# A change to a kernel

A Trainium2 kernel in Tile. Each change is traced through the code before it is run; then its result is given, and at the end why.

## The inputs

From the reference program:

~~~python
D_MODEL = 2048
BATCH = 1
SEQ = 256
DEPTH = 1
CHUNK = 64
Q_BLOCK = 128
EPS = 1e-6
SB_HEADS = 4
HEAD_DIM = 128
SB_WIDTH = SB_HEADS * HEAD_DIM
FOX_HEADS = 4
FOX_WIDTH = FOX_HEADS * HEAD_DIM
SSM_HEAD_DIM = 64
SSM_HEADS = 16
SSM_INNER = SSM_HEADS * SSM_HEAD_DIM
SSM_GROUPS = 2
SSM_STATE = 128
CONV_WIDTH = 4
SSM_CONV_DIM = SSM_INNER + 2 * SSM_GROUPS * SSM_STATE
N_BRANCH = 3
IN_PROJ_SIZES = (SB_WIDTH, SB_WIDTH, SB_WIDTH,
                 FOX_WIDTH, FOX_WIDTH, FOX_WIDTH, FOX_HEADS,
                 SSM_INNER, SSM_CONV_DIM, SSM_HEADS,
                 N_BRANCH * D_MODEL)
IN_PROJ_WIDTH = sum(IN_PROJ_SIZES)
N_EXPERTS = 16
N_EXPERT_GROUPS = 4
EXPERTS_PER_GROUP = N_EXPERTS // N_EXPERT_GROUPS
TOPK_GROUPS = 1
TOP_K = 2
D_FF_EXPERT = 1024
kernel_name = 'hybrid_sb_fox_ssd_moe_encoder'
~~~

The reference program's inputs, by name, type and shape:

~~~text
x: float32 [1, 256, 2048]
c: float32 [1, 2048]
w_ada: float32 [1, 2048, 12288]
b_ada: float32 [1, 12288]
g_norm_mix: float32 [1, 2048]
w_in: float32 [1, 2048, 11796]
b_fgate: float32 [1, 4]
g_q_fox: float32 [1, 128]
g_k_fox: float32 [1, 128]
conv_w: float32 [1, 4, 1536]
conv_b: float32 [1, 1536]
dt_bias: float32 [1, 16]
a_log: float32 [1, 16]
d_skip: float32 [1, 16]
g_ssm_norm: float32 [1, 1024]
w_branch_sb: float32 [1, 512, 2048]
w_branch_fox: float32 [1, 512, 2048]
w_branch_ssm: float32 [1, 1024, 2048]
w_out: float32 [1, 2048, 2048]
g_norm_ffn: float32 [1, 2048]
w_router: float32 [2048, 16]
b_router: float32 [16]
w_e_gate: float32 [1, 16, 2048, 1024]
w_e_up: float32 [1, 16, 2048, 1024]
w_e_down: float32 [1, 16, 1024, 2048]
~~~

## The kernel

This version passes the check below. Parts that the changes do not touch are left out, as marked.

~~~python
import math
from contextlib import ExitStack, contextmanager, nullcontext
import concourse.bass as bass
import concourse.tile as tile
from concourse import mybir
from concourse.masks import make_identity
from concourse._compat import with_exitstack
F32 = mybir.dt.float32
F32R = mybir.dt.float32r
BF16 = mybir.dt.bfloat16
U32 = mybir.dt.uint32
I32 = mybir.dt.int32
AF = mybir.ActivationFunctionType
ALU = mybir.AluOpType
AX = mybir.AxisListType
PSUM = bass.MemoryType.PSUM
DRAM = bass.MemoryType.DRAM
P = 128
D = 2048
KD = D // P
S = 256
NT = S // P
EPS = 1e-6
NH = 4
SSM_H = 16
SSM_I = 1024
CONV = 1536
NE = 16
FF = 1024
CAP = 64
C_SBQ, C_SBK, C_SBV = 0, 512, 1024
C_FXQ, C_FXK, C_FXV, C_FXF = 1536, 2048, 2560, 3072
C_Z, C_XBC, C_DT, C_GATE = 3076, 4100, 5636, 5652
SCALE = 128 ** -0.5
NEG = -1.0e30
ADA1 = 1.1
ADA2 = 0.85
NAT = 3
ROT2 = 12
GR = ((0, 4), (4, 8), (8, 16))
MODN = (2, 2, 4, 4, 4)
MODR = (1.0, 1.2)
NRAWC = 3
NRAW2 = 2
NRAWB = 1
WG0 = (2, 3, 4, 5)
NEARLY = 3
WG1 = (3, 7, 11, 15)
WD1 = (3, 7)
WG = (3, 7, 11, 15)
WD = ()
NLATE = 14
WG2 = (3, 7, 11, 15)
WD2 = (3, 7)
WT = ()
NRAW = 6
@with_exitstack
def kernel_body(
    ctx: ExitStack,
    tc: tile.TileContext,
    x, c, w_ada, b_ada, g_norm_mix, w_in, b_fgate, g_q_fox, g_k_fox, conv_w, conv_b,
    dt_bias, a_log, d_skip, g_ssm_norm, w_branch_sb, w_branch_fox, w_branch_ssm, w_out,
    g_norm_ffn, w_router, b_router, w_e_gate, w_e_up, w_e_down, out,
):
    nc = tc.nc
    act, dve, pool, pe, sp = nc.scalar, nc.vector, nc.gpsimd, nc.tensor, nc.sync
    ctx.enter_context(nc.allow_non_contiguous_dma(reason="rows of weight chunks, broadcast rows"))
    x_v = x[0].rearrange("(t p) d -> p t d", p=P)
    out_v = out[0].rearrange("(t p) d -> p t d", p=P)
    w_ada_v = w_ada[0].rearrange("(k p) n -> p k n", p=P)
    w_in_v = w_in[0].rearrange("(k p) n -> p k n", p=P)
    def open_pool(**kw):
        st = ctx.enter_context(ExitStack())
        return st, st.enter_context(tc.tile_pool(**kw))
    const = ctx.enter_context(tc.tile_pool(name="const", bufs=1, side="left"))
    wraw = ctx.enter_context(tc.tile_pool(name="wraw", bufs=NRAW, side="left"))
    wspl = ctx.enter_context(tc.tile_pool(name="wspl", bufs=3, side="left"))
# ... lines 78 to 80 left out
    ident = const.tile([P, P], F32)
    make_identity(nc, ident)
    ones = const.tile([P, P], F32)
    dve.memset(ones, 1.0)
    def tri(name, op, on, scale=1, width=P, dt=F32, pl=None):
        t = (pl or ui).tile([P, width], dt, name=name)
        pool.memset(t, on)
        pool.affine_select(out=t[:, 0:P], in_=t[:, 0:P], pattern=[[scale, P]], compare_op=op,
                           fill=0.0, base=0, channel_multiplier=-scale)
        return t
# ... lines 91 to 93 left out
    nones = ui.tile([P, P], F32)
    dve.memset(nones, -1.0)
    ogt = ui.tile([P, 2 * P], F32)
    dve.memset(ogt[:, 0:P], 1.0)
    dve.tensor_copy(ogt[:, P:2 * P], gt)
    negm = ui.tile([P, P], F32)
# ... lines 100 to 102 left out
    R_GS, R_CB, R_CW, R_GQ, R_GK = 32, 40, 52, 100, 101
    crow = pre.tile([KD, P], F32)
    sp.dma_start(out=crow, in_=c[0].rearrange("(k p) -> k p", p=P))
    rows = pre.tile([P, 2, P], F32)
    dve.memset(rows, 0.0)
    act.dma_start(out=rows[0:2 * KD, 1, :], in_=b_ada[0, 0:2 * D].rearrange("(k p) -> k p", p=P))
    act.dma_start(out=rows[2 * KD:3 * KD, 1, :], in_=g_norm_mix[0].rearrange("(k p) -> k p", p=P))
    for r0, src in ((R_GS, g_ssm_norm), (R_CB, conv_b),
                    (R_GQ, g_q_fox), (R_GK, g_k_fox)):
        n = src.shape[1] // P
        pool.dma_start(out=rows[r0:r0 + n, 0, :], in_=src[0].rearrange("(k p) -> k p", p=P))
    pool.dma_start(out=rows[R_CW:R_CW + 48, 0, :],
                  in_=conv_w[0].rearrange("w (k p) -> (w k) p", p=P))
    colt = ui.tile([P, 2, P], F32)
    cols = colt[:, 0, :]
    def bcast_row(name, src, n):
        t = const.tile([P, n], F32, name=name)
        pool.dma_start(out=t, in_=src.rearrange("(o n) -> o n", o=1).to_broadcast([P, n]))
        return t
# ... lines 122 to 126 left out
    iota = const.tile([P, 2 * CAP], F32)
    pool.iota(iota.rearrange("p (a s) -> p a s", s=CAP), pattern=[[0, 2], [1, CAP]], base=1,
              channel_multiplier=0, allow_small_or_imprecise_dtypes=True)
    ecnt = const.tile([P, NE], F32)
    pool.iota(ecnt, pattern=[[-1, NE]], base=NE, channel_multiplier=0,
              allow_small_or_imprecise_dtypes=True)
    id2 = const.tile([P, P], F32)
    for i in range(2):
        dve.tensor_tensor(id2[:, i * CAP:(i + 1) * CAP], ident[:, 0:CAP], ident[:, CAP:P], op=ALU.add)
    modT = const.tile([P, 2, KD], F32)
    badT = colt[:, 1, 0:2 * KD].rearrange("p (v k) -> p v k", k=KD)
    g1T = colt[:, 1, 2 * KD:3 * KD]
    cs = const.tile([P, KD], F32)
    scl_m = const.tile([P, KD], F32)
    dram = ctx.enter_context(tc.tile_pool(name="dram", bufs=1, space=DRAM))
    sumd = dram.tile([4, D], F32)
    rowd = dram.tile([4, D], F32)
    lately = [None] * 3
    @contextmanager
    def behind_lately():
        with tc.issue_after(lately[0].ins), tc.issue_after(lately[1].ins), tc.issue_after(lately[2].ins):
            yield
    def split_w(raw, n=1024):
        h = wspl.tile([P, 1024], F32R, name="wH")
        lately[0] = act.copy(h[:, 0:n], raw)
        l = wspl.tile([P, 1024], F32R, name="wL")
        lately[1] = dve.tensor_tensor(l[:, 0:n], raw, h[:, 0:n].bitcast(F32), op=ALU.subtract)
        return h, l
    def split_to(h, l, src):
        act.copy(h, src)
        dve.tensor_tensor(l, src, h.bitcast(F32), op=ALU.subtract)
    def rsqrt(p, name, ms, n):
        v = p.tile([P, n], F32, name=name + "_v")
        rsqrt.first = dve.tensor_scalar(v, ms, EPS, None, op0=ALU.add)
        r = p.tile([P, n], F32, name=name + "_r")
        rsqrt.root = act.activation(r, v, AF.Sqrt)
        dve.reciprocal(r, r)
        u = p.tile([P, n], F32, name=name + "_u")
        dve.tensor_tensor(u, r, r, op=ALU.mult)
        dve.tensor_tensor(u, u, v, op=ALU.mult)
        dve.tensor_scalar(u, u, -0.5, 1.5, op0=ALU.mult, op1=ALU.add)
        dve.tensor_tensor(r, r, u, op=ALU.mult)
        return r
    rot = [[wraw] * NRAW, 0]
    def raw_tile(pl=None):
        if pl is None:
            pl = rot[0][rot[1] % len(rot[0])]
            rot[1] += 1
        t = pl.tile([P, 2048], F32, name="wr")
        return t
    def load_w(view, k0, nk, c0, cn, pl=None):
        t = raw_tile(pl)
        v = t[:, 0:nk * cn].rearrange("p (k n) -> p k n", n=cn)
        sp.dma_start(out=v, in_=view[:, k0:k0 + nk, c0:c0 + cn])
        return t
    mxp, mx_pool = open_pool(name="mxp", bufs=2, space=PSUM)
# ... lines 183 to 186 left out
    def mx():
        pl = mx_pools[nmx[0] % len(mx_pools)]
        nmx[0] += 1
        t = pl.tile([P, 512], F32, name="mx")
        return t
# ... lines 192 to 194 left out
    def cols_prep(i):
        ps = mx()
        pe.transpose(ps[:, 0:P], rows[:, i, :], ident)
        dve.tensor_copy(colt[:, i, :], ps[:, 0:P])
    cols_prep(1)
    def ada_cols(c0, cn, acc, pl, behind):
        step = 1024 // cn
        nb, b0 = cn // P, c0 // P
# ... lines 203 to 230 left out
    def ada_rest():
        for v in (2, 4, 3, 5):
            for q in range(2):
                ac = ad.tile([P, 1024], F32, name="acc_r", bufs=2)
# ... lines 235 to 244 left out
                for i in range(2):
                    red = ad.tile([P, 512], F32, name="red")
# ... lines 247 to 250 left out
            mr = ad.tile([KD, 3, P], F32, name="red")
# ... lines 252 to 261 left out
    def ada_need(*vs):
        while not ada_have.issuperset(vs):
            next(ada_step.gen, 0)
    class Every:
        def __init__(self, gen):
            self.gen, self.t = gen, 0.0
        def __call__(self, n):
            self.t += n
            while self.t >= 1 and next(self.gen, 0) != 0:
                self.t -= 1
    ada_step = Every(ada_rest())
    def mm_tok(ps, xH, xL, kx, wH, wL, first, last, ts=range(NT)):
        for t in ts:
            o = ps[t] if isinstance(ps, list) else ps[:, t, :]
            a, b = xH[:, kx, t * P:(t + 1) * P], xL[:, kx, t * P:(t + 1) * P]
            pe.matmul(o, lhsT=a, rhs=wH, start=first, stop=False)
            pe.matmul(o, lhsT=a, rhs=wL, start=False, stop=False)
            lately[2] = pe.matmul(o, lhsT=b, rhs=wH, start=False, stop=last)
    def mm_ch(ps, nb, xH, xL, kx, wH, wL, first, last):
        for b in range(nb):
            o = ps[:, b, :]
            a, l = wH[:, b * P:(b + 1) * P], wL[:, b * P:(b + 1) * P]
            pe.matmul(o, lhsT=a, rhs=xH[:, kx, :], start=first and b % 2 == 0, stop=False,
                      skip_group_check=True)
            pe.matmul(o, lhsT=a, rhs=xL[:, kx, :], start=False, stop=False, skip_group_check=True)
            pe.matmul(o, lhsT=l, rhs=xH[:, kx, :], start=False, stop=last, skip_group_check=True)
    def as_mode(ps, mode):
        return ps if mode == "tok" else ps.rearrange("p t (b s) -> p (t b) s", s=S)
    def mm_part(pv, mode, raw, k0, nk, xH, xL, kfirst, klast):
        for h0 in range(0, nk, 2):
            wH, wL = split_w(raw[:, h0 * 512:(h0 + 2) * 512])
            for j in range(2):
                k = k0 + h0 + j
                a, l = wH[:, j * 512:(j + 1) * 512], wL[:, j * 512:(j + 1) * 512]
                if mode == "tok":
                    mm_tok(pv, xH, xL, k, a, l, k == kfirst, k == klast)
                else:
                    mm_ch(pv, 4, xH, xL, k, a, l, k == kfirst, k == klast)
    def mm_full(pv, mode, raw, k0, nk, xT, kfirst, klast):
        for j in range(nk):
            k = k0 + j
            w = raw[:, j * 512:(j + 1) * 512]
            if mode == "tok":
                for t in range(NT):
                    pe.matmul(pv[:, t, :], lhsT=xT[:, k, t * P:(t + 1) * P], rhs=w, start=k == kfirst,
                              stop=k == klast)
            else:
                for b in range(4):
                    pe.matmul(pv[:, b, :], lhsT=w[:, b * P:(b + 1) * P], rhs=xT[:, k, :],
                              start=k == kfirst and b % 2 == 0, stop=k == klast, skip_group_check=True)
    def dn_tile(pl):
        t = pl.tile([P, 2, 512], F32, name="dn")
        return t
    def project(view, ks, c0, mode, xH, xL, ada):
        pv = as_mode(dn_tile(dn_pool), mode)
        for k0 in range(ks[0], ks[1], 4):
            nk = min(4, ks[1] - k0)
            raw = load_w(view, k0, nk, c0, 512)
            mm_part(pv, mode, raw, k0, nk, xH, xL, ks[0], ks[1] - 1)
            ada()
        return pv
    hH = h_pool.tile([P, KD, S], F32R)
    hL = h_pool.tile([P, KD, S], F32R)
# ... lines 325 to 327 left out
    U = ui.tile([P, 12, S + 4], F32)
    z = ui.tile([P, NT, SSM_I], F32)
    pool.memset(U[:, :, 0:4], 0.0)
    fqT = fi.tile([P, NH, S], F32)
    fkT = fi.tile([P, NH, S], F32)
    fv = fi.tile([P, NT, 512], F32)
    qT = si.tile([P, NH, S], F32)
    kT = si.tile([P, NH, S], F32)
    v = si.tile([P, NT, 512], F32)
# ... lines 337 to 340 left out
    yT = pre.tile([P, KD, S], F32)
    def evac(dst, pv, g):
        if g == 0:
            act.copy(dst, pv)
        else:
            dve.tensor_tensor(dst, pv, dst, op=ALU.add)
    def modulation():
        k0 = 0
        for n in MODN:
            acc = pre.tile([P, 2, n * P], F32, name="acc", bufs=2)
# ... lines 351 to 360 left out
    xt = [araw.tile([P, D], F32, name="wr") for _ in range(NT)]
    for t in range(NT):
        sp.dma_start(out=xt[t], in_=x_v[:, t, :])
    msx = pre.tile([P, NT], F32)
# ... lines 365 to 373 left out
    for k2 in range(KD // 2):
        ps = mx()
# ... lines 376 to 384 left out
        tiles = [as_mode(dn_tile(pl), m) for pl, (_, m, _) in zip((dn_pool, dn_pool, ea_pool), set_sb)]
# ... lines 386 to 398 left out
        for pv, (_, _, dst) in zip(tiles, set_sb):
            evac(dst, pv, g)
    def other_set(g, st, ada):
        for c0, m, dst in st:
            evac(dst, project(w_in_v, GR[g], c0, m, hH, hL, ada), g)
    def proj(c0, mode, ada):
        return project(w_in_v, (0, KD), c0, mode, hH, hL, ada)
    mod_step = Every(mods)
    NG = len(GR)
# ... lines 408 to 420 left out
    def out_tiles(n, k):
        op, out_pool = open_pool(name="out" + n, bufs=1, side="right")
        outps.append(op)
        oH[n] = out_pool.tile([P, k, S], F32R, name="oH" + n)
        oL[n] = out_pool.tile([P, k, S], F32R, name="oL" + n)
    out_tiles("sb", 4)
    sbp, sb = open_pool(name="sbp", bufs=1, side="right")
    Z = sb.tile([P, NH, 384], F32)
    sp_ = sb.tile([P, NH, 384], F32)
    ls = sb.tile([P, NH, 384], F32)
    for h in range(NH):
        ps = mx()
# ... lines 433 to 440 left out
    def keep_past(t3):
        for c0 in (0, S):
            pool.affine_select(out=t3[:, :, c0:c0 + P], in_=t3[:, :, c0:c0 + P],
                               pattern=[[0, NH], [1, P]], compare_op=ALU.is_gt, fill=0.0,
                               base=0, channel_multiplier=-1)
    keep_past(Z)
    for h in range(NH):
        ps = mx()
# ... lines 449 to 454 left out
    def weighted_values(name, wT, vt):
        for h in range(NH):
            ps = mx()
            pe.matmul(ps[:, 0:S], lhsT=vt[:, 0, h * P:(h + 1) * P], rhs=wT[:, h, 0:S],
                      start=True, stop=False)
            pe.matmul(ps[:, P:S], lhsT=vt[:, 1, h * P:(h + 1) * P], rhs=wT[:, h, S:384],
                      start=False, stop=True)
            split_to(oH[name][:, h, :], oL[name][:, h, :], ps[:, 0:S])
# ... lines 463 to 474 left out
        wH, wL = split_w(wsm[:, g * 8:(g + 1) * 8, :].rearrange("p k n -> p (k n)"))
# ... lines 476 to 479 left out
    smT = fx.tile([P, S], F32)
    act.copy(smT, ps_sm[:, 0:S])
    ps = mx()
# ... lines 483 to 485 left out
    sm = ui.tile([P, NT, 20], F32)
    smx = ui.tile([P, NT, 20], F32)
    smt = ui.tile([P, NT, 20], F32)
    smu = ui.tile([P, NT, 20], F32)
# ... lines 490 to 505 left out
    lf = ui.tile([P, NT, NH], F32)
    dve.tensor_scalar(lf, sm[:, :, 0:4], -1.0, None, op0=ALU.mult)
    dt_ = sm[:, :, 4:20]
    la = ui.tile([P, NT, SSM_H], F32)
# ... lines 510 to 514 left out
    sq = fx.tile([P, NH, S], F32)
    gqs = const.tile([P, 1], F32)
    dve.tensor_scalar(gqs, cols[:, R_GQ:R_GQ + 1], SCALE, None, op0=ALU.mult)
    msq = fx.tile([P, 16], F32)
# ... lines 519 to 538 left out
    pT = fx.tile([P, NH, 384], F32)
    fst = fx.tile([P, NH, NT, 3], F32)
    rg0 = fx.tile([P, NH, P], F32)
    rg1 = fx.tile([P, NH, S], F32)
# ... lines 543 to 545 left out
    for h in range(NH):
        pr = fx.tile([P, 384], F32, name="pr", bufs=2)
        ps = mx()
# ... lines 549 to 572 left out
    for b in range(12):
        o = ss.tile([P, S], F32, name="cv", bufs=2)
# ... lines 575 to 581 left out
    xs = ss.tile([P, NT, SSM_I], F32)
    xdt = ss.tile([P, NT, SSM_I], F32)
# ... lines 584 to 594 left out
    cbm = ss.tile([P, 2, 384], F32)
    for g in range(2):
        ps = mx()
# ... lines 598 to 601 left out
    for c0 in (0, S):
# ... lines 603 to 607 left out
    for h8 in range(2):
        yp = [mx() for _ in range(NT)]
        for hh in range(8):
            h = h8 * 8 + hh
            R = ss.tile([P, 384], F32, name="R", bufs=2)
# ... lines 613 to 618 left out
            M = ss.tile([P, 384], F32, name="M", bufs=3)
# ... lines 620 to 630 left out
    msy = ss.tile([P, NT], F32)
# ... lines 632 to 636 left out
        ps = mx()
# ... lines 638 to 654 left out
    def m_tile(shape, dt):
        t = mt_pool.tile(shape, dt, name="m", bufs=4)
        return t
# ... lines 658 to 660 left out
    for n in range(4):
        merged = mg.tile([P, NT, 512], F32)
        for i, (name, wb, kb) in enumerate(branches):
            ps = proj(C_GATE + i * D + n * 512, "tok", lambda: ada_step(ADA2))
            sg = mg.tile([P, NT, 512], F32, name="sg")
            act.activation(sg, ps, AF.Sigmoid)
            ps = project(wb[0].rearrange("(k p) n -> p k n", p=P), (0, kb), n * 512, "tok",
                         oH[name], oL[name], lambda: ada_step(ADA2))
            if i == 0:
                dve.tensor_tensor(merged, ps, sg, op=ALU.mult)
            else:
                if i == 1:
                    dve.tensor_tensor(sg, ps, sg, op=ALU.mult)
                else:
                    for t in range(NT):
                        dve.scalar_tensor_tensor(sg[:, t, :], ps[:, t, :], ry[:, t:t + 1], sg[:, t, :],
                                                 op0=ALU.mult, op1=ALU.mult)
                dve.tensor_tensor(merged, merged, sg, op=ALU.add)
        if n == 0:
            rot[0] = [wraw] * NRAW + [wrawb] * NRAWB
        for b2 in range(2):
# ... lines 682 to 686 left out
            k = n * 4 + b2 * 2
            pv = ps.rearrange("p (k s) -> p k s", s=S)
            split_to(mH[k // 8][:, k % 8:k % 8 + 2, :], mL[k // 8][:, k % 8:k % 8 + 2, :], pv)
    mgp.close()
    for op in reversed(outps):
# ... lines 692 to 698 left out
    x2 = x2_pool.tile([P, NT, D], F32)
    fnp, fn = open_pool(name="fnp", bufs=2, side="right")
    def row_bcast(dst, v, c0, c1):
        pool.dma_start(out=dst, in_=rowd[v:v + 1, c0:c1].to_broadcast([P, c1 - c0]))
    v2 = fn.tile([P, NT, D], F32, bufs=1)
    sh3 = constb.tile([P, 256], BF16)
    sel3 = constb.tile([P, 8, CAP], BF16)
    pool.memset(sh3, 0.0)
    pool.memset(sel3, 0.0)
    for q in range(3):
        pool.affine_select(out=sel3, in_=sel3, pattern=[[-1, 8], [0, CAP]], compare_op=ALU.not_equal,
                           fill=1.0, base=-32 * q, channel_multiplier=1)
    def shift_prep():
        sh = fn.tile([P, 256], F32, name="tmp")
        pt = fn.tile([P, 256], BF16, name="tmp")
        pool.memset(sh, 0.0)
        for q in range(3):
            pool.dma_start(out=sh[32 * q:32 * q + 8, :], in_=rowd[1].rearrange("(k c) -> k c", c=256))
        for q in range(3):
            act.copy(pt, sh)
            act.copy(sh3[32 * q:32 * q + 32, :], pt[32 * q:32 * q + 32, :])
            if q < 2:
                dve.tensor_tensor(sh, sh, pt, op=ALU.subtract)
    shsc = fn.tile([P, 2, KD], F32, bufs=1)
    wr = fn.tile([P, KD, NE], F32, bufs=1)
    act.dma_start(out=wr, in_=w_router.rearrange("(k p) e -> p k e", p=P))
    def router_prep():
        mr = fn.tile([KD, 2, P], F32, name="prep", bufs=1)
        for i in range(2):
            pool.dma_start(out=mr[:, i, :], in_=rowd[1 + i].rearrange("(k p) -> k p", p=P))
        ps = mx()
# ... lines 730 to 735 left out
        ps = mx()
# ... lines 737 to 739 left out
        col = fn.tile([NE, P], F32, name="prep", bufs=1)
        dve.tensor_copy(col, ps[0:NE, 0:1].to_broadcast([NE, P]))
        ps = mx()
        pe.transpose(ps[:, 0:NE], col, ident[0:NE, 0:NE])
        dve.tensor_copy(shr, ps[:, 0:NE])
    wrA = fn.tile([P, KD, NE], F32, bufs=1)
    shr = fn.tile([P, NE], F32, bufs=1)
    wg_v = w_e_gate[0].rearrange("e (k p j) n -> e p k j n", p=P, j=2)
    wu_v = w_e_up[0].rearrange("e (k p j) n -> e p k j n", p=P, j=2)
    wd_v = w_e_down[0].rearrange("e (k j p) n -> e p k j n", p=P, j=2)
    late = []
    def load_e(view, j=2):
        t = raw_tile()
        sp.dma_start(out=t.rearrange("p (j n) -> p j n", j=j), in_=view)
        return t
    w_out_v = w_out[0].rearrange("(k p) n -> p k n", p=P)
    mss = fn.tile([P, NT, 4], F32, bufs=1)
    le_b = tri("le_b", ALU.is_ge, 1.0, width=2 * P, dt=BF16, pl=constb)
    warm = fn.tile([P, 1], F32, bufs=1)
    dve.memset(warm, 1.0)
    lgp = mx()
    for n in range(4):
        c0, c1 = n * 512, (n + 1) * 512
        gch = fn.tile([P, 2, 512], F32, bufs=1)
        row_bcast(gch[:, 0, :], 0, c0, c1)
        row_bcast(gch[:, 1, :], 2, c0, c1)
        ps = dn_tile(dn_pool)
        ps = [ps[:, 0, :], mx() if n == 3 else ps[:, 1, :]]
        for k0 in range(0, KD, 4):
            raw = load_w(w_out_v, k0, 4, c0, 512)
            if k0 + 4 < KD:
                i = k0 // 8
                mm_part(ps, "tok", raw, k0 % 8, 4, mH[i], mL[i], -8 * i, KD - 1 - 8 * i)
            else:
                ws = [split_w(raw[:, i * 1024:(i + 1) * 1024]) for i in range(2)]
                for t in range(NT):
                    for k in range(k0, KD):
                        j = (k - k0) % 2 * 512
                        wH, wL = [w[:, j:j + 512] for w in ws[(k - k0) // 2]]
                        mm_tok(ps, mH[1], mL[1], k - 8, wH, wL, False, k == KD - 1, (t,))
            if k0 == 4:
                sp.dma_start(out=x2[:, :, c0:c1], in_=x_v[:, :, c0:c1])
            if n == 0 and k0 == ROT2:
                rot[0] = [wraw] * NRAW + [wrawb] * NRAWB + [wrawc] * NRAWC + [wraw2] * NRAW2
        if n == 0:
            with behind_lately():
                router_prep()
                shift_prep()
        if n == 3:
            act.activation(warm, warm, AF.Sqrt)
        def scale_part():
            for t in range(NT):
                dve.tensor_tensor(v2[:, t, c0:c1], x2[:, t, c0:c1], gch[:, 1, :], op=ALU.mult)
        x2T = fn.tile([P, 4, S], F32, bufs=1)
        for t in range(NT):
            xc = x2[:, t, c0:c1]
            tmp = fn.tile([P, 512], F32)
            dve.tensor_tensor(tmp, ps[t], gch[:, 0, :], op=ALU.mult)
            summed = dve.tensor_tensor(xc, xc, tmp, op=ALU.add)
            if n == 3:
                if t == 0:
                    early, parts0 = load_e(wg_v[0][:, 0]), []
                with tc.issue_after(summed.ins):
                    parts0.append(split_w(early[:, t * 1024:(t + 1) * 1024]))
            pst = mx()
            for b in range(4):
                pe.transpose(pst[:, b * P:(b + 1) * P], xc[:, b * P:(b + 1) * P], ident)
            act.activation(tmp, xc, AF.Square, scale=D ** -0.5, accum_out=mss[:, t, n:n + 1])
            cp = dve.tensor_copy if n == 3 and t == 1 else act.copy
            cp(x2T[:, :, t * P:(t + 1) * P], pst.rearrange("p (k s) -> p k s", s=P))
            for b in range(4):
                k = n * 4 + b
                pe.matmul(lgp[0:NE, t * P:(t + 1) * P], lhsT=wrA[:, k, :], rhs=x2T[:, b, t * P:(t + 1) * P],
                          start=k == 0 and t == 0, stop=k == KD - 1, skip_group_check=True)
        if n < 3:
            scale_part()
    ms2 = fn.tile([P, NT], F32)
    dve.tensor_reduce(ms2, mss, axis=AX.X, op=ALU.add)
    r2 = rsqrt(fn, "r2", ms2, NT)
    with tc.issue_after(rsqrt.root.ins):
        act.activation(warm, warm, AF.Sigmoid)
    h2 = [m_tile([P, NT, D], BF16) for _ in range(3)]
    def h2_part(n, ts=range(NT)):
        cl = slice(n * 512, (n + 1) * 512)
        for t in ts:
            u, rt = v2[:, t, cl], r2[:, t:t + 1]
            act.activation(h2[0][:, t, cl], u, AF.Copy, scale=rt)
            dve.scalar_tensor_tensor(u, u, rt, h2[0][:, t, cl], op0=ALU.mult, op1=ALU.subtract)
            act.copy(h2[1][:, t, cl], u)
            dve.tensor_tensor(h2[2][:, t, cl], u, h2[1][:, t, cl], op=ALU.subtract)
    def b3(a, n):
        return a.rearrange("p (o n) -> p o n", o=1).to_broadcast([P, NT, n])
    def small(name, *shape, dt=F32, pl=fn):
        t = pl.tile([P] + list(shape), dt, name=name, bufs=1)
        return t
    lgs = fn.tile([NE, S], F32, name="tmp")
# ... lines 836 to 841 left out
    for t in range(NT):
        dve.scalar_tensor_tensor(aff[:, t, :], lg[:, t, :], r2[:, t:t + 1], shr, op0=ALU.mult,
                                 op1=ALU.add)
    sigm = act.activation(aff, aff, AF.Sigmoid)
    sel = small("sel", NT, NE)
    dve.tensor_tensor(sel, aff, b3(brt_b, NE), op=ALU.add)
# ... lines 848 to 854 left out
    def per_t(fn_):
        for t in range(NT):
            i = fn_(t)
        return i
    m4, o4 = small("m4", NT, 2), small("o4", NT, 4)
    dve.tensor_reduce(m4[:, :, 0], gs, axis=AX.X, op=ALU.max)
    per_t(lambda t: dve.scalar_tensor_tensor(o4[:, t, :], gs[:, t, :], m4[:, t, 0:1], ecnt[:, 0:4],
                                             op0=ALU.is_equal, op1=ALU.mult))
    dve.tensor_reduce(m4[:, :, 1], o4, axis=AX.X, op=ALU.max)
    per_t(lambda t: dve.tensor_scalar(o4[:, t, :], o4[:, t, :], m4[:, t, 1:2], NEG, op0=ALU.is_lt,
                                      op1=ALU.mult))
    sel4 = sel.rearrange("p t (g i) -> p (t g) i", i=4)
# ... lines 867 to 870 left out
    asg = small("asg", NT, NE, dt=BF16)
    per_t(lambda t: dve.max(out=m8[:, t, :], in_=sel[:, t, :]))
    per_t(lambda t: dve.tensor_scalar(sc[:, t, :], sel[:, t, :], m8[:, t, 1:2], 2.0 * NE, op0=ALU.is_gt,
                                      op1=ALU.mult))
    per_t(lambda t: dve.scalar_tensor_tensor(sd[:, t, :], sel[:, t, :], m8[:, t, 1:2], ecnt,
                                             op0=ALU.is_ge, op1=ALU.mult))
    dve.tensor_tensor(sc, sc, sd, op=ALU.add)
    per_t(lambda t: dve.max(out=m8[:, t, :], in_=sc[:, t, :]))
    chosen = per_t(lambda t: dve.tensor_scalar(asg[:, t, :], sc[:, t, :], m8[:, t, 1:2], None,
                                               op0=ALU.is_ge))
    rkp = mx()
# ... lines 882 to 885 left out
    pe.matmul(rk[:, 1, :], lhsT=le_b[:, P:2 * P], rhs=asg[:, 0, :], start=False, stop=True)
    rank = small("rank", NT, NE, pl=constb)
    dve.tensor_tensor(rank, rk, asg, op=ALU.mult)
    def one_hot(rke):
        O = constb.tile([P, NT, CAP], BF16, name="O", bufs=2)
        dve.tensor_tensor(O, iota[:, 0:CAP].rearrange("p (o s) -> p o s", o=1).to_broadcast([P, NT, CAP]),
                          rke.to_broadcast([P, NT, CAP]), op=ALU.is_equal)
        return O
    O0 = one_hot(rank[:, :, 0:1])
    with tc.issue_after(chosen.ins), tc.issue_after(sigm.ins):
        h2_part(0)
    cmb = small("cmb", NT, NE, pl=constb)
    dve.tensor_tensor(cmb, asg, aff, op=ALU.mult)
    wsum = small("wsum", NT)
    dve.tensor_reduce(wsum, cmb, axis=AX.X, op=ALU.add)
    dve.reciprocal(wsum, wsum)
    dve.tensor_tensor(cmb, cmb, wsum.rearrange("p (t o) -> p t o", o=1).to_broadcast([P, NT, NE]),
                      op=ALU.mult)
    cnp = mx()
# ... lines 905 to 908 left out
    dve.tensor_copy(cn, cnp[:, 0:NE])
    dve.tensor_scalar(xr_f[:, 0:NE], cn, float(CAP), None, op0=ALU.is_gt)
    for q in (2, 3):
        dve.scalar_tensor_tensor(xr_f[:, 0:NE], cn, float(q * CAP), xr_f[:, 0:NE], op0=ALU.is_gt,
                                 op1=ALU.add)
    dve.tensor_reduce(xr_f[:, NE:NE + 1], xr_f[:, 0:NE], axis=AX.X, op=ALU.max)
# ... lines 915 to 920 left out
    def mx2():
        t = mx_pool.tile([P, 512], F32, name="mx")
        return t
    moep, moe = open_pool(name="moep", bufs=2, side="right")
    def ring():
        t = ring_pool.tile([P, 2, 512], F32, name="ring")
        return t
    def gather(O, X, kg=8):
        for g in range(KD // kg):
            yield
            ps = mx2()
            for kk in range(kg):
                k2, j = divmod(g * kg + kk, 2)
                o = ps[:, kk * CAP:(kk + 1) * CAP]
                pe.matmul(o, lhsT=sh3[:, j:256:2], rhs=sel3[:, k2, :], start=True, stop=False)
                i = 0
                for t in range(NT):
                    for part in h2:
                        pe.matmul(o, lhsT=part[:, t, k2 * 256 + j:(k2 + 1) * 256:2], rhs=O[:, t, :],
                                  start=False, stop=i == 5)
                        i += 1
            pv = ps[:, 0:kg * CAP].rearrange("p (k s) -> p k s", s=CAP)
            xk = X(g * kg, kg)
            split_to(xk[:, :, 0:CAP], xk[:, :, CAP:P], pv)
    def rows_of(*tiles):
        def rows(k, n=1):
            t, k = (tiles[0], k) if len(tiles) == 1 else (tiles[k // 8], k % 8)
            return t[:, k:k + n, :]
        return rows
    def x_tile():
        hs = []
        for _ in range(2):
            X = moe.tile([P, 8, P], F32R, name="X", bufs=3)
            hs.append(X)
        return rows_of(*hs)
    def scatter(rke, cme):
        OC = moe.tile([P, NT, P], F32, name="OC", bufs=1)
        for t in range(NT):
            dve.tensor_scalar(OC[:, t, :], iota, rke[:, t, :], cme[:, t, :],
                              op0=ALU.is_equal, op1=ALU.mult)
        ps = mx2()
        for t in range(NT):
            pe.transpose(ps[:, t * P:(t + 1) * P], OC[:, t, :], ident)
        OT = moe.tile([P, S], F32, name="OT", bufs=4)
        act.copy(OT, ps[:, 0:S])
        return OT
    def whole_g(e):
        return WG1 if e < NEARLY else WG if e < NLATE else WG2
    def whole_d(e):
        return WD1 if e < NEARLY else WD if e < NLATE else WD2
    def unit(lhs, view, nk2, whole=(), before=None):
        acc = ring()
        for k2 in range(nk2):
            raw = early if before and k2 == 0 else load_e(view(k2))
            if before:
                if k2 in (2, 4, 6):
                    with tc.issue_after(chosen.ins), tc.issue_after(sigm.ins):
                        if k2 == 6:
                            scale_part()
                        h2_part(k2 // 2)
                next(before, 0)
            for j in range(2):
                k = k2 * 2 + j
                if k in whole:
                    for cc in range(2):
                        c0 = j * 1024 + cc * 512
                        pe.matmul(acc[:, cc, :], lhsT=lhs(k)[:, 0, :].bitcast(F32), rhs=raw[:, c0:c0 + 512],
                                  start=k == 0, stop=k == 2 * nk2 - 1)
                    continue
                with tc.issue_after(chosen.ins) if before else nullcontext():
                    wH, wL = parts0[j] if before and k2 == 0 else split_w(raw[:, j * 1024:(j + 1) * 1024])
                for cc in range(2):
                    for i, w in enumerate((wH, wL)):
                        pe.matmul(acc[:, cc, :], lhsT=lhs(k)[:, 0, :], rhs=w[:, cc * 512:(cc + 1) * 512],
                                  start=k == 0 and i == 0, stop=k == 2 * nk2 - 1 and i == 1)
        return acc
    def hidden(raw):
        pss = []
        for g in range(2):
            ps = mx2()
            for b in range(4):
                pe.matmul(ps[:, b * P:(b + 1) * P], lhsT=raw[:, (4 * g + b) * P:(4 * g + b + 1) * P], rhs=id2,
                          start=True, stop=True)
            pss.append(ps.rearrange("p (k s) -> p k s", s=P)[:, :, 0:CAP])
        return pss
    def gate_unit(wg, X, whole, before=None):
        acc = unit(X, lambda k2: wg[:, k2], 8, whole, before)
        raw = moe.tile([P, 1024], F32, name="graw", bufs=1)
        act.copy(raw, acc.rearrange("p a b -> p (a b)"))
        sg = moe.tile([P, 8, CAP], F32, name="sgt")
        for g, ps in enumerate(hidden(raw)):
            act.activation(sg[:, 4 * g:4 * g + 4, :], ps, AF.Silu)
        return sg
    def up_unit(wu, X, sg, whole):
        acc = unit(X, lambda k2: wu[:, k2], 8, whole)
        raw = moe.tile([P, 1024], F32, name="graw", bufs=1)
        act.copy(raw, acc.rearrange("p a b -> p (a b)"))
        A = moe.tile([P, 8, P], F32R, name="A")
        for g, ps in enumerate(hidden(raw)):
            sv = sg[:, 4 * g:4 * g + 4, :]
            dve.tensor_tensor(sv, ps, sv, op=ALU.mult)
        split_to(A[:, :, 0:CAP], A[:, :, CAP:P], sg)
        return A
    def down_unit(wd, A, odd, whole=()):
        ys = []
        if odd:
            yo = m_tile([P, D], F32)
        for hf in range(2):
            acc = unit(rows_of(A), lambda k2: wd[:, k2, :, hf * 1024:(hf + 1) * 1024], 4, whole)
            if odd:
                y = yo[:, hf * 1024:(hf + 1) * 1024]
            else:
                y = late[0].tile([P, 1024], F32, name="Y", bufs=2)
            dve.tensor_tensor(y, acc.rearrange("p a b -> p (a b)"), late[1][:, hf * 1024:(hf + 1) * 1024],
                              op=ALU.mult)
            ys.append(y)
        return ys
    def combine(es):
        for hf in range(2):
            for t in range(NT):
                for cc in range(2):
                    ps = mx2()
                    for i, (OT, ys) in enumerate(es):
                        pe.matmul(ps, lhsT=OT[:, t * P:(t + 1) * P],
                                  rhs=ys[hf][:, cc * 512:(cc + 1) * 512],
                                  start=i == 0, stop=i == len(es) - 1)
                    c0 = hf * 1024 + cc * 512
                    ya = x2[:, t, c0:c0 + 512]
                    dve.tensor_tensor(ya, ps, ya, op=ALU.add)
    state, sgs, done = {}, {}, []
    def start(e):
        rke = rank[:, :, e:e + 1]
        if e == 0:
            X = rows_of(m_tile([P, KD, P], F32R))
            parts = gather(O0, X, 2)
            next(parts)
            sgs[e] = gate_unit(wg_v[e], X, WG0, parts)
        else:
            X = x_tile()
            list(gather(one_hot(rke), X))
            sgs[e] = gate_unit(wg_v[e], X, whole_g(e))
        state[e] = X, scatter(rke, cmb[:, :, e:e + 1])
    start(0)
    def up(e):
        return up_unit(wu_v[e], state[e][0], sgs[e], whole_g(e))
    for e in range(NE - 1):
        A, OT = up(e), state[e][1]
        start(e + 1)
        if e == 0:
            rot[0] = [wraw] * NRAW + [wrawb] * NRAWB + [wrawc] * NRAWC
            wr2p.close()
            latep, lt = open_pool(name="latep", bufs=1, side="left")
            late.append(lt)
            late.append(lt.tile([P, D], F32, name="gfB"))
            row_bcast(late[1], 3, 0, D)
        if e == NE - 2:
            A_last = up(NE - 1)
        done.append((OT, down_unit(wd_v[e], A, e % 2, whole_d(e))))
        if len(done) == 2:
            combine(done)
            done = []
    A, OT = A_last, state[NE - 1][1]
    y_last = m_tile([P, D], F32)
    wl_v = w_e_down[0, NE - 1].rearrange("(b p) n -> p b n", p=P)
    for n in range(4):
        cl = slice(n * 512, (n + 1) * 512)
        acc = ring()
        for b0 in (0, 4):
            raw = load_e(wl_v[:, b0:b0 + 4, cl], 4)
            for hf in range(2):
                both = [b0 + hf * 2 + j for j in range(2)]
                part = raw[:, hf * 1024:(hf + 1) * 1024]
                if both[1] in WT:
                    for j, b in enumerate(both):
                        pe.matmul(acc[:, 0, :], lhsT=A[:, b, :].bitcast(F32), rhs=part[:, j * 512:(j + 1) * 512],
                                  start=b == 0, stop=b == 7)
                    continue
                ws = split_w(part)
                for j, b in enumerate(both):
                    for i, w in enumerate(ws):
                        pe.matmul(acc[:, 0, :], lhsT=A[:, b, :], rhs=w[:, j * 512:(j + 1) * 512],
                                  start=b == 0 and i == 0, stop=b == 7 and i == 1)
        y = y_last[:, cl]
        dve.tensor_tensor(y, acc[:, 0, :], late[1][:, cl], op=ALU.mult)
        OTp, yp = done[0]
        pss = [mx2() for _ in range(NT)]
        for i, (o, yy) in enumerate(((OTp, yp[n // 2][:, n % 2 * 512:(n % 2 + 1) * 512]), (OT, y))):
            for t in range(NT):
                pe.matmul(pss[t], lhsT=o[:, t * P:(t + 1) * P], rhs=yy, start=i == 0, stop=i == 1)
        for t in range(NT):
            dve.tensor_tensor(x2[:, t, cl], pss[t], x2[:, t, cl], op=ALU.add)
            sp.dma_start(out=out_v[:, t, cl], in_=x2[:, t, cl])
    with tc.If(nc.values_load(xr_i[0:1, NE:NE + 1], min_val=0, max_val=3) > 0):
        with tc.For_i(0, NE) as ev:
            nr = nc.values_load(xr_i[0:1, bass.ds(ev, 1)], min_val=0, max_val=3)
            rke = moe.tile([P, NT, 1], F32, bufs=1)
            cme = moe.tile([P, NT, 1], F32, bufs=1)
            dve.tensor_copy(rke, rank[:, :, bass.ds(ev, 1)])
            dve.tensor_copy(cme, cmb[:, :, bass.ds(ev, 1)])
            with tc.For_i(0, nr):
                dve.tensor_scalar(rke, rke, -float(CAP), None, op0=ALU.add)
                X, OT = x_tile(), scatter(rke, cme)
                list(gather(one_hot(rke), X))
                A = up_unit(wu_v[bass.ds(ev, 1)][0], X, gate_unit(wg_v[bass.ds(ev, 1)][0], X, ()), ())
                combine([(OT, down_unit(wd_v[bass.ds(ev, 1)][0], A, True))])
        sp.dma_start(out=out_v, in_=x2)
_INS = ["x", "c", "w_ada", "b_ada", "g_norm_mix", "w_in", "b_fgate", "g_q_fox", "g_k_fox", "conv_w",
        "conv_b", "dt_bias", "a_log", "d_skip", "g_ssm_norm", "w_branch_sb", "w_branch_fox",
        "w_branch_ssm", "w_out", "g_norm_ffn", "w_router", "b_router", "w_e_gate", "w_e_up",
        "w_e_down"]
def kernel(**inputs):
    import numpy as _np
# ... lines 1133 to 1137 left out
    for name in _INS:
        a = _np.ascontiguousarray(inputs[name])
        arrays[f"in_{name}_dram"] = a
        args.append(nc.dram_tensor(f"in_{name}_dram", a.shape, mybir.dt.from_np(a.dtype),
                                   kind="ExternalInput").ap())
    args.append(nc.dram_tensor("out_0_dram", (1, S, D), F32, kind="ExternalOutput").ap())
    with _tile.TileContext(nc) as tc:
        kernel_body(tc, *args)
    r = _run(nc, [arrays], core_ids=[0])
    return r.results[0]["out_0_dram"]
~~~

## The check

Each version is built for the chip and then run in the instruction-level simulator with its race detector on. The run must end, and the outputs must be finite and agree with the reference within bounds. A version can fail by a data race, a semaphore race, a deadlock, NaN or inf, wrong values, a read of memory that it has not written, or a refusal by the build. The simulator fills memory that was never written with NaN and refuses most reads of bytes that still belong to an earlier tile. Tile gives a tile its slot at its first write; tiles of one tag take their slots in the order in which the code first writes them, while other ready work may be reordered; a deadlock over slots is found when the kernel is built.

## Change 1, to the kernel above

~~~diff
--- before.py
+++ after.py
@@ -43,16 +43,6 @@
 NRAWC = 3
 NRAW2 = 2
 NRAWB = 1
-WG0 = (2, 3, 4, 5)
-NEARLY = 3
-WG1 = (3, 7, 11, 15)
-WD1 = (3, 7)
-WG = (3, 7, 11, 15)
-WD = ()
-NLATE = 14
-WG2 = (3, 7, 11, 15)
-WD2 = (3, 7)
-WT = ()
 NRAW = 6
 @with_exitstack
 def kernel_body(
@@ -796,11 +786,6 @@
             tmp = fn.tile([P, 512], F32)
             dve.tensor_tensor(tmp, ps[t], gch[:, 0, :], op=ALU.mult)
             summed = dve.tensor_tensor(xc, xc, tmp, op=ALU.add)
-            if n == 3:
-                if t == 0:
-                    early, parts0 = load_e(wg_v[0][:, 0]), []
-                with tc.issue_after(summed.ins):
-                    parts0.append(split_w(early[:, t * 1024:(t + 1) * 1024]))
             pst = mx()
             for b in range(4):
                 pe.transpose(pst[:, b * P:(b + 1) * P], xc[:, b * P:(b + 1) * P], ident)
@@ -939,20 +924,10 @@
                         pe.matmul(o, lhsT=part[:, t, k2 * 256 + j:(k2 + 1) * 256:2], rhs=O[:, t, :],
                                   start=False, stop=i == 5)
                         i += 1
-            pv = ps[:, 0:kg * CAP].rearrange("p (k s) -> p k s", s=CAP)
-            xk = X(g * kg, kg)
-            split_to(xk[:, :, 0:CAP], xk[:, :, CAP:P], pv)
-    def rows_of(*tiles):
-        def rows(k, n=1):
-            t, k = (tiles[0], k) if len(tiles) == 1 else (tiles[k // 8], k % 8)
-            return t[:, k:k + n, :]
-        return rows
+            act.copy(X[:, g * kg:(g + 1) * kg, :], ps[:, 0:kg * CAP].rearrange("p (k s) -> p k s", s=CAP))
     def x_tile():
-        hs = []
-        for _ in range(2):
-            X = moe.tile([P, 8, P], F32R, name="X", bufs=3)
-            hs.append(X)
-        return rows_of(*hs)
+        X = moe.tile([P, KD, CAP], F32, name="X", bufs=3)
+        return X
     def scatter(rke, cme):
         OC = moe.tile([P, NT, P], F32, name="OC", bufs=1)
         for t in range(NT):
@@ -964,69 +939,56 @@
         OT = moe.tile([P, S], F32, name="OT", bufs=4)
         act.copy(OT, ps[:, 0:S])
         return OT
-    def whole_g(e):
-        return WG1 if e < NEARLY else WG if e < NLATE else WG2
-    def whole_d(e):
-        return WD1 if e < NEARLY else WD if e < NLATE else WD2
-    def unit(lhs, view, nk2, whole=(), before=None):
+    soon, todo = [], []
+    def between():
+        for jobs in (soon, todo):
+            if jobs:
+                return jobs.pop(0)()
+    def pair(acc, cc, lhs, k, rhs, last):
+        for j in range(2):
+            pe.matmul(acc[j * CAP:(j + 1) * CAP, cc, :], lhsT=lhs[:, k + j, :], rhs=rhs[j],
+                      start=k == 0, stop=k == last)
+    def drain():
+        while soon:
+            between()
+    def unit(lhs, view, nk2):
         acc = ring()
         for k2 in range(nk2):
-            raw = early if before and k2 == 0 else load_e(view(k2))
-            if before:
-                if k2 in (2, 4, 6):
-                    with tc.issue_after(chosen.ins), tc.issue_after(sigm.ins):
-                        if k2 == 6:
-                            scale_part()
-                        h2_part(k2 // 2)
-                next(before, 0)
-            for j in range(2):
-                k = k2 * 2 + j
-                if k in whole:
-                    for cc in range(2):
-                        c0 = j * 1024 + cc * 512
-                        pe.matmul(acc[:, cc, :], lhsT=lhs(k)[:, 0, :].bitcast(F32), rhs=raw[:, c0:c0 + 512],
-                                  start=k == 0, stop=k == 2 * nk2 - 1)
-                    continue
-                with tc.issue_after(chosen.ins) if before else nullcontext():
-                    wH, wL = parts0[j] if before and k2 == 0 else split_w(raw[:, j * 1024:(j + 1) * 1024])
-                for cc in range(2):
-                    for i, w in enumerate((wH, wL)):
-                        pe.matmul(acc[:, cc, :], lhsT=lhs(k)[:, 0, :], rhs=w[:, cc * 512:(cc + 1) * 512],
-                                  start=k == 0 and i == 0, stop=k == 2 * nk2 - 1 and i == 1)
+            raw = load_e(view(k2))
+            for cc in range(2):
+                pair(acc, cc, lhs, 2 * k2, [raw[:, j * 1024 + cc * 512:j * 1024 + (cc + 1) * 512]
+                                            for j in range(2)], 2 * nk2 - 2)
+            between()
         return acc
-    def hidden(raw):
-        pss = []
-        for g in range(2):
+    def hidden(acc):
+        raw = moe.tile([P, 1024], F32, name="graw", bufs=2)
+        act.copy(raw, acc.rearrange("p a b -> p (a b)"))
+        def rest():
             ps = mx2()
-            for b in range(4):
-                pe.matmul(ps[:, b * P:(b + 1) * P], lhsT=raw[:, (4 * g + b) * P:(4 * g + b + 1) * P], rhs=id2,
+            for b in range(8):
+                pe.matmul(ps[:, b * CAP:(b + 1) * CAP], lhsT=raw[:, b * P:(b + 1) * P], rhs=id2[:, 0:CAP],
                           start=True, stop=True)
-            pss.append(ps.rearrange("p (k s) -> p k s", s=P)[:, :, 0:CAP])
-        return pss
-    def gate_unit(wg, X, whole, before=None):
-        acc = unit(X, lambda k2: wg[:, k2], 8, whole, before)
-        raw = moe.tile([P, 1024], F32, name="graw", bufs=1)
-        act.copy(raw, acc.rearrange("p a b -> p (a b)"))
+            return ps.rearrange("p (k s) -> p k s", s=CAP)
+        return rest
+    def gate_unit(wg, X):
+        rest = hidden(unit(X, lambda k2: wg[:, k2], 8))
         sg = moe.tile([P, 8, CAP], F32, name="sgt")
-        for g, ps in enumerate(hidden(raw)):
-            act.activation(sg[:, 4 * g:4 * g + 4, :], ps, AF.Silu)
+        soon.insert(0, lambda: act.activation(sg, rest(), AF.Silu))
         return sg
-    def up_unit(wu, X, sg, whole):
-        acc = unit(X, lambda k2: wu[:, k2], 8, whole)
-        raw = moe.tile([P, 1024], F32, name="graw", bufs=1)
-        act.copy(raw, acc.rearrange("p a b -> p (a b)"))
-        A = moe.tile([P, 8, P], F32R, name="A")
-        for g, ps in enumerate(hidden(raw)):
-            sv = sg[:, 4 * g:4 * g + 4, :]
-            dve.tensor_tensor(sv, ps, sv, op=ALU.mult)
-        split_to(A[:, :, 0:CAP], A[:, :, CAP:P], sg)
+    def up_unit(wu, X, sg):
+        rest = hidden(unit(X, lambda k2: wu[:, k2], 8))
+        A = moe.tile([P, 8, CAP], F32, name="A")
+        soon.insert(0, lambda: dve.tensor_tensor(A, rest(), sg, op=ALU.mult))
         return A
-    def down_unit(wd, A, odd, whole=()):
+    def flush():
+        while soon or todo:
+            between()
+    def down_unit(wd, A, odd):
         ys = []
         if odd:
             yo = m_tile([P, D], F32)
         for hf in range(2):
-            acc = unit(rows_of(A), lambda k2: wd[:, k2, :, hf * 1024:(hf + 1) * 1024], 4, whole)
+            acc = unit(A, lambda k2: wd[:, k2, :, hf * 1024:(hf + 1) * 1024], 4)
             if odd:
                 y = yo[:, hf * 1024:(hf + 1) * 1024]
             else:
@@ -1036,36 +998,51 @@
             ys.append(y)
         return ys
     def combine(es):
+        def part(hf, t, cc):
+            ps = mx2()
+            for i, (OT, ys) in enumerate(es):
+                pe.matmul(ps, lhsT=OT[:, t * P:(t + 1) * P], rhs=ys[hf][:, cc * 512:(cc + 1) * 512],
+                          start=i == 0, stop=i == len(es) - 1)
+            c0 = hf * 1024 + cc * 512
+            ya = x2[:, t, c0:c0 + 512]
+            dve.tensor_tensor(ya, ps, ya, op=ALU.add)
         for hf in range(2):
             for t in range(NT):
                 for cc in range(2):
-                    ps = mx2()
-                    for i, (OT, ys) in enumerate(es):
-                        pe.matmul(ps, lhsT=OT[:, t * P:(t + 1) * P],
-                                  rhs=ys[hf][:, cc * 512:(cc + 1) * 512],
-                                  start=i == 0, stop=i == len(es) - 1)
-                    c0 = hf * 1024 + cc * 512
-                    ya = x2[:, t, c0:c0 + 512]
-                    dve.tensor_tensor(ya, ps, ya, op=ALU.add)
-    state, sgs, done = {}, {}, []
-    def start(e):
+                    todo.append(lambda hf=hf, t=t, cc=cc: part(hf, t, cc))
+    state, done = {}, []
+    def prepare(e):
         rke = rank[:, :, e:e + 1]
-        if e == 0:
-            X = rows_of(m_tile([P, KD, P], F32R))
-            parts = gather(O0, X, 2)
-            next(parts)
-            sgs[e] = gate_unit(wg_v[e], X, WG0, parts)
-        else:
-            X = x_tile()
-            list(gather(one_hot(rke), X))
-            sgs[e] = gate_unit(wg_v[e], X, whole_g(e))
-        state[e] = X, scatter(rke, cmb[:, :, e:e + 1])
-    start(0)
-    def up(e):
-        return up_unit(wu_v[e], state[e][0], sgs[e], whole_g(e))
+        X = x_tile()
+        state[e] = [X, None]
+        parts = gather(one_hot(rke), X)
+        next(parts)
+        soon.append(lambda: next(parts, 0))
+        soon.append(lambda: next(parts, 0))
+        def weights():
+            state[e][1] = scatter(rke, cmb[:, :, e:e + 1])
+        soon.append(weights)
+    X0 = x_tile()
+    state[0] = [X0, None]
+    parts = gather(O0, X0, 4)
+    next(parts)
+    next(parts)
+    for n in range(1, 4):
+        with tc.issue_after(chosen.ins), tc.issue_after(sigm.ins):
+            if n == 3:
+                scale_part()
+            h2_part(n)
+        soon.append(lambda: next(parts, 0))
+    soon.insert(1, lambda: None)
+    def weights0():
+        state[0][1] = scatter(rank[:, :, 0:1], cmb[:, :, 0:1])
+    soon.append(weights0)
+    sg = gate_unit(wg_v[0], X0)
     for e in range(NE - 1):
-        A, OT = up(e), state[e][1]
-        start(e + 1)
+        prepare(e + 1)
+        A = up_unit(wu_v[e], state[e][0], sg)
+        sg = gate_unit(wg_v[e + 1], state[e + 1][0])
+        assert len(soon) == 1
         if e == 0:
             rot[0] = [wraw] * NRAW + [wrawb] * NRAWB + [wrawc] * NRAWC
             wr2p.close()
@@ -1074,11 +1051,13 @@
             late.append(lt.tile([P, D], F32, name="gfB"))
             row_bcast(late[1], 3, 0, D)
         if e == NE - 2:
-            A_last = up(NE - 1)
-        done.append((OT, down_unit(wd_v[e], A, e % 2, whole_d(e))))
+            A_last = up_unit(wu_v[NE - 1], state[NE - 1][0], sg)
+        ys = down_unit(wd_v[e], A, e % 2)
+        done.append((state[e][1], ys))
         if len(done) == 2:
             combine(done)
             done = []
+    flush()
     A, OT = A_last, state[NE - 1][1]
     y_last = m_tile([P, D], F32)
     wl_v = w_e_down[0, NE - 1].rearrange("(b p) n -> p b n", p=P)
@@ -1087,19 +1066,8 @@
         acc = ring()
         for b0 in (0, 4):
             raw = load_e(wl_v[:, b0:b0 + 4, cl], 4)
-            for hf in range(2):
-                both = [b0 + hf * 2 + j for j in range(2)]
-                part = raw[:, hf * 1024:(hf + 1) * 1024]
-                if both[1] in WT:
-                    for j, b in enumerate(both):
-                        pe.matmul(acc[:, 0, :], lhsT=A[:, b, :].bitcast(F32), rhs=part[:, j * 512:(j + 1) * 512],
-                                  start=b == 0, stop=b == 7)
-                    continue
-                ws = split_w(part)
-                for j, b in enumerate(both):
-                    for i, w in enumerate(ws):
-                        pe.matmul(acc[:, 0, :], lhsT=A[:, b, :], rhs=w[:, j * 512:(j + 1) * 512],
-                                  start=b == 0 and i == 0, stop=b == 7 and i == 1)
+            for b in (0, 2):
+                pair(acc, 0, A, b0 + b, [raw[:, (b + j) * 512:(b + j + 1) * 512] for j in range(2)], 6)
         y = y_last[:, cl]
         dve.tensor_tensor(y, acc[:, 0, :], late[1][:, cl], op=ALU.mult)
         OTp, yp = done[0]
@@ -1121,8 +1089,12 @@
                 dve.tensor_scalar(rke, rke, -float(CAP), None, op0=ALU.add)
                 X, OT = x_tile(), scatter(rke, cme)
                 list(gather(one_hot(rke), X))
-                A = up_unit(wu_v[bass.ds(ev, 1)][0], X, gate_unit(wg_v[bass.ds(ev, 1)][0], X, ()), ())
+                sg = gate_unit(wg_v[bass.ds(ev, 1)][0], X)
+                flush()
+                A = up_unit(wu_v[bass.ds(ev, 1)][0], X, sg)
+                flush()
                 combine([(OT, down_unit(wd_v[bass.ds(ev, 1)][0], A, True))])
+                flush()
         sp.dma_start(out=out_v, in_=x2)
 _INS = ["x", "c", "w_ada", "b_ada", "g_norm_mix", "w_in", "b_fgate", "g_q_fox", "g_k_fox", "conv_w",
         "conv_b", "dt_bias", "a_log", "d_skip", "g_ssm_norm", "w_branch_sb", "w_branch_fox",
~~~

### Trace

1. The diff, hunk by hunk.
 - The constants `WG0` to `WT` go.
 - The n == 3 prefetch (`early`, `parts0`) goes; it used tags wr, wH and wL.
 - `gather` writes one F32 copy into `X[:, g*kg:(g+1)*kg, :]`, and `x_tile` becomes one `[P, KD, CAP]` F32 tile, bufs=3.
 - `rows_of`, `whole_g` and `whole_d` go. Queues `soon` and `todo`, plus `between`, `pair`, `drain` and `flush`, come.
 - `unit` accumulates even k into PSUM partitions 0-63 and odd k into 64-127.
 - `hidden` copies acc to `graw` (bufs 1 to 2) and defers the rest; Silu and the product with sg become queued jobs; A becomes `[P, 8, CAP]` F32.
 - `combine` queues eight jobs. `prepare` and an expert-0 prologue replace `start`.
 - The last-expert loop uses `pair`; the overflow loop gains `flush()`.

2. Do removed names still have readers? `WT` was read in the last loop, which now calls `pair`. `early` and `parts0` were read in the old `unit`. `rows_of` was read in `x_tile`, `down_unit` and `start`, all replaced. `up_unit` and `down_unit` calls in the overflow block match the new signatures. `nullcontext` merely leaves `unit`; its import stays.

3. PSUM bits in `pair`. For k2 = 0, `start=k == 0` holds for both j. Does the second start erase the first group? The Trainium skill's PSUM page makes the zero region the bank times the written 32-partition quadrants. j=0 writes quadrants 0 and 1, j=1 writes 2 and 3, so the clears are disjoint, and cc selects another bank. The calls carry k = 0, 2, ..., 14 and `last` = 2*8-2 = 14, so the stop comes on the final pair; for nk2=4 `last` is 6. Groups on different quadrants are independent on that page, so no partial sum is lost.

4. Is the second operand legal? Output partition 64 with M=64 puts a column tile at 64, an allowed start. Both matmuls use all 128 rows, so no different row tiles meet in one bank; the page allows different column tiles there. lhsT and rhs are both plain F32 from SBUF, N=512 fits one bank. The group check without `skip_group_check` is not visible, but the two groups share no quadrant.

5. Are halves summed? `id2[:, 0:CAP]` is `ident[:, 0:64] + ident[:, 64:128]`, so row s and row s+64 of `raw` add. Eight outputs of 64 columns fill 512 F32, one bank; each is a single start/stop matmul, so clearing bits between them loses no data. For down, `iota` repeats 1..64 twice, so OT has equal rows s and s+64, and `combine` sums the halves of Y. Values agree.

6. Index map. `gather` fills k = 2*k2+j with columns `k2*256+j` step 2; the weights view "(k p j)" has the same order, and `lhs[:, k + j, :]` meets `raw[:, j*1024 + ...]`. For down, "(k j p)" gives block 2*k2+j, the block that `hidden` numbers b. In the last loop `raw[:, (b+j)*512...]` meets `A[:, b0+b+j, :]`. All match.

7. Expert 0 order. kg=4: group g reads h2 columns 512g to 512g+511, exactly chunk g. The first `next` stops at a yield; the second emits g=0 after `h2_part(0)`. Chunks 1 to 3 follow, then soon = [g1, none, g2, g3, weights0]. In `gate_unit`: k2=0 reads k 0,1 and g1 runs; k2=1 reads 2,3; k2=2 reads 4,5 (written by g1), then g2; k2=3 reads 6,7, then g3; k2=4 reads 8,9; k2=6 reads 12,13. No read precedes its write in code order. `scale_part` runs before `h2_part(3)`, with c0, c1 and gch still those of n=3.

8. Main loop, e=0. soon = [silu0, g0, g1, weights1] after `prepare(1)`. `up_unit` pops all four within eight trips, then queues the A0 job. `gate_unit` for expert 1 reads X1, already gathered; its first trip pops A0, which reads sg0 written by silu0. Left: [silu1], so `assert len(soon) == 1` holds. `down_unit(0)` reads A0, and its first `between` pops silu1. Middle trip e=2: soon = [g0, g1, weights3]; up leaves five pops for `todo`, gate pops A2 and the other three. The assert holds again.

9. e=14: after gate 15, [silu15]; `A_last`'s unit pops it, then queues A15; `down_unit(14)` pops A15 first. `flush` finds nothing needed by `pair` missing, and `state[15][1]` was set in up(14). `done` holds expert 14 only. Late binding: `parts`, `e`, `rke` are locals of `prepare`; `hf`, `t`, `cc` are defaults; `sg` is a parameter or local. `es` keeps the old list when `done` is rebound.

10. Slots with deferred combine. OT has four buffers: combine of 0,1 runs in up(2)/gate(3) after weights3, so OT0 to OT3 are live, four. OT4 is first written in up(3), after all eight jobs. Y has two: down(2) writes Y after the jobs of pair 0,1 are emitted (5+3=8). m has four: three h2 tiles and one yo; yo for e=3 comes after those jobs too, and `y_last` after those of 12,13. X: at most two of three live. graw: two, each consumed before the second later one. O: O_e's gathers precede O_{e+2}. A: A14 and A15 fit two.

11. PSUM slots: could a job hold an mx bank across another? `gather` yields before `mx2()`, `rest` is consumed at once, and `part` ends in its add. No cycle.

12. Space per partition: graw +4096 bytes; A is 2 x 2048 instead of 2 x 4096, -4096. X stays 3 x 4096. Net zero; expert 0's X leaves the m tag.

13. Overflow loop: the queues are empty on entry, `flush()` follows gate, up and combine, so sg and A are emitted before their reads and nothing crosses the loop edge. `list(gather(...))` emits both kg=8 groups. This closes.

14. Weighing: no fault was found. The riskiest access is the pair of open accumulation groups in one bank, closed by `acc[j * CAP:(j + 1) * CAP, cc, :]` lying in separate quadrants; next is the OT ring, at exactly four live tiles. The residual doubt is an unseen builder check on these column tiles. The forecast is that it passes.

Verdict before the run: it passes the check (chance of passing: 84 in 100).

### Result

The version passed the check. It also gave the right result on a Trainium2 chip.

## Why change 1 passed

A near version read memory that it had not written, or went out of bounds:

~~~text
RuntimeError: Attempt to read data for sbuf tensor X_7479 (id: 992) accessed memory that's potentially conflicting with
  - X_6647 (line 929, id: 911)
~~~

From that version to this one:

~~~diff
--- before.py
+++ after.py
@@ -940,12 +940,16 @@
         act.copy(OT, ps[:, 0:S])
         return OT
-    todo = []
+    soon, todo = [], []
     def between():
-        if todo:
-            todo.pop(0)()
+        for jobs in (soon, todo):
+            if jobs:
+                return jobs.pop(0)()
     def pair(acc, cc, lhs, k, rhs, last):
         for j in range(2):
             pe.matmul(acc[j * CAP:(j + 1) * CAP, cc, :], lhsT=lhs[:, k + j, :], rhs=rhs[j],
                       start=k == 0, stop=k == last)
+    def drain():
+        while soon:
+            between()
     def unit(lhs, view, nk2):
         acc = ring()
@@ -970,13 +974,13 @@
         rest = hidden(unit(X, lambda k2: wg[:, k2], 8))
         sg = moe.tile([P, 8, CAP], F32, name="sgt")
-        todo.insert(0, lambda: act.activation(sg, rest(), AF.Silu))
+        soon.insert(0, lambda: act.activation(sg, rest(), AF.Silu))
         return sg
     def up_unit(wu, X, sg):
         rest = hidden(unit(X, lambda k2: wu[:, k2], 8))
         A = moe.tile([P, 8, CAP], F32, name="A")
-        todo.insert(0, lambda: dve.tensor_tensor(A, rest(), sg, op=ALU.mult))
+        soon.insert(0, lambda: dve.tensor_tensor(A, rest(), sg, op=ALU.mult))
         return A
     def flush():
-        while todo:
+        while soon or todo:
             between()
     def down_unit(wd, A, odd):
@@ -1014,9 +1018,9 @@
         parts = gather(one_hot(rke), X)
         next(parts)
-        todo.append(lambda: next(parts, 0))
-        todo.append(lambda: next(parts, 0))
+        soon.append(lambda: next(parts, 0))
+        soon.append(lambda: next(parts, 0))
         def weights():
             state[e][1] = scatter(rke, cmb[:, :, e:e + 1])
-        todo.append(weights)
+        soon.append(weights)
     X0 = x_tile()
     state[0] = [X0, None]
@@ -1029,9 +1033,9 @@
                 scale_part()
             h2_part(n)
-        todo.append(lambda: next(parts, 0))
-    todo.insert(1, lambda: None)
+        soon.append(lambda: next(parts, 0))
+    soon.insert(1, lambda: None)
     def weights0():
         state[0][1] = scatter(rank[:, :, 0:1], cmb[:, :, 0:1])
-    todo.append(weights0)
+    soon.append(weights0)
     sg = gate_unit(wg_v[0], X0)
     for e in range(NE - 1):
@@ -1039,4 +1043,5 @@
         A = up_unit(wu_v[e], state[e][0], sg)
         sg = gate_unit(wg_v[e + 1], state[e + 1][0])
+        assert len(soon) == 1
         if e == 0:
             rot[0] = [wraw] * NRAW + [wrawb] * NRAWB + [wrawc] * NRAWC
~~~

Most fragile is the moment when `gate_unit` for expert e+1 first reads an X whose gathers are deferred jobs. `next(parts)` in `prepare` stops at the yield before `mx2()`, so it writes nothing; the first gather must be popped within the eight trips of `up_unit(e)`, the second before k2=4 of the `gate_unit` that follows. `for jobs in (soon, todo):` guarantees that: at e=2 `soon` holds g0, g1 and the weights job, and those go first. Five of the eight combine jobs follow in `up_unit(2)`, and the other three in the next `gate_unit` after A2.

The near version kept one list. `combine` had already appended eight jobs after e=1, and `prepare(3)` appended its three behind them. The eight trips of `up_unit(2)` popped only combine jobs, so `gate_unit` for expert 3 read X3 on its first trip with no gather emitted. With `bufs=3`, X3 shares X0's slot. The message names X_7479 and X_6647 but no experts; that these are X3 and X0 is likely.

The deciding rule is in the code (queue order against eight pops), together with the check's stated refusal of bytes that still belong to an earlier tile.

The trace in hindsight. The forecast was right. Step 8 decided it: its middle trip e=2, with `soon` served first and "up leaves five pops for `todo`", recounts correctly as 8-3=5 and then 8-5=3. It did not name the single-list failure, and step 14 ranked the PSUM pair as riskier, yet its count closes the real risk. The passed check settles step 4's doubt about the group check and the column tile at partition 64. The overflow path of step 13 rests on code order; that any run took it is not shown.

To carry over. When the writes of a tile are deferred into a job queue, count the jobs ahead of them against the pops before the first read, on a trip where older jobs are still queued as well as on the first trip.
